# A change to a kernel

A Trainium2 kernel in Tile. Each change is traced through the code before it is run; then its result is given, and at the end why.

## The inputs

From the reference program:

~~~python
D_MODEL = 2048
BATCH = 1
SEQ = 256
DEPTH = 2
DIFF_HEADS = 8
DIFF_HD = 64
DIFF_VD = 2 * DIFF_HD
DIFF_W = DIFF_HEADS * DIFF_VD
Q_BLOCK = 128
ROPE_THETA = 10000.0
LRU_W = 512
LRU_BLOCKS = 8
LRU_BD = LRU_W // LRU_BLOCKS
CONV_W = 4
LRU_C = 8.0
GLA_HEADS = 4
GLA_DK = 64
GLA_DV = 128
GLA_KW = GLA_HEADS * GLA_DK
GLA_VW = GLA_HEADS * GLA_DV
GLA_RANK = 16
GLA_NORMALIZER = 16.0
GLA_CHUNK = 64
D_MIX = DIFF_W + LRU_W + GLA_VW
IN_SIZES = (DIFF_HEADS * 2 * DIFF_HD, DIFF_HEADS * 2 * DIFF_HD, DIFF_W,
            LRU_W, LRU_W,
            GLA_KW, GLA_KW, GLA_VW, GLA_VW, GLA_RANK)
N_IN = sum(IN_SIZES)
D_FF = -(-8 * D_MODEL // (3 * 256)) * 256
NORM_EPS = 1e-6
kernel_name = 'hybrid_diffattn_rglru_gla_parallel_heads'
_first_inputs = setup_inputs
_narrow_inputs = setup_inputs
~~~

The reference program's inputs, by name, type and shape:

~~~text
x: float32 [1, 256, 2048]
pre_mix_norm: float32 [2, 2048]
post_mix_norm: float32 [2, 2048]
pre_ffn_norm: float32 [2, 2048]
post_ffn_norm: float32 [2, 2048]
w_in: float32 [2, 2048, 5648]
w_out: float32 [2, 2048, 2048]
lambda_q1: float32 [2, 64]
lambda_k1: float32 [2, 64]
lambda_q2: float32 [2, 64]
lambda_k2: float32 [2, 64]
diff_subln: float32 [2, 128]
conv_w: float32 [2, 4, 512]
conv_b: float32 [2, 512]
w_rgate: float32 [2, 8, 64, 64]
b_rgate: float32 [2, 512]
w_igate: float32 [2, 8, 64, 64]
b_igate: float32 [2, 512]
lru_lambda: float32 [2, 512]
w_gla_gate_up: float32 [2, 16, 256]
b_gla_gate: float32 [2, 256]
gla_norm: float32 [2, 128]
w_ffn_gate: float32 [2, 2048, 5632]
w_ffn_up: float32 [2, 2048, 5632]
w_ffn_down: float32 [2, 5632, 2048]
~~~

## The kernel

This version passes the check below. Parts that the changes do not touch are left out, as marked.

~~~python
import math
from collections import Counter
from contextlib import ExitStack
import concourse.bass as bass
import concourse.tile as tile
from concourse import mybir
from concourse._compat import with_exitstack
from concourse.masks import make_identity
F32 = mybir.dt.float32
F32R = mybir.dt.float32r
BF16 = mybir.dt.bfloat16
I32 = mybir.dt.int32
U32 = mybir.dt.uint32
AF = mybir.ActivationFunctionType
ALU = mybir.AluOpType
AX = mybir.AxisListType
P = 128
S = 256
NT = 2
D = 2048
DC = D // P
F = 5632
DEPTH = 2
EPS = 1e-6
NEG = -1e30
NV = 136
V_PREMIX, V_PREFFN, V_CONVW, V_CONVB, V_BR, V_BI, V_LAM, V_BG, V_GN, V_SUB = (
    0, 32, 64, 96, 104, 112, 120, 128, 132, 134)
B_Q, B_K, B_V = ((0, 512), (512, 512)), ((1024, 512), (1536, 512)), ((2048, 512), (2560, 512))
B_LG, B_LX, B_QK, B_GV, B_GO0, B_GO1 = (3072, 512), (3584, 512), (4096, 512), (4608, 512), (5120, 264), (5384, 264)
IN_ORDER = (B_Q[0], B_K[0], B_V[0], B_Q[1], B_K[1], B_V[1], B_LX, B_QK, B_GO0, B_GO1, B_GV, B_LG)
OUT_CHUNKS = (0, 1, 2, 3, 4, 5, 6, 7, 12, 13, 14, 15, 8, 9, 10, 11)
FFN_PARTS = ((0, 4), (4, 8), (8, 11))
NRAW = 4
NHI = 10
LOOK = 8
SKEW = 6
W_X = 20.0
X_AT = 4
W_NORM = (3.2, 4.5)
W_NB = 1.0
class Lane:
    def __init__(self):
        self.clk, self.jobs, self.free, self.done, self.use = 0.0, [], {}, {}, Counter()
    def add(self, rank, gen):
        job = [rank, gen, 0.0, None, 0.0, None]
        self.jobs.append(job)
        self._next(job)
    def _next(self, job):
        try:
            wait, job[3], job[4], job[5] = next(job[1])
            job[2] = self.clk + wait
        except StopIteration:
            self.jobs.remove(job)
    def _at(self, job):
        if job[5] is not None and not job[5]():
            return math.inf
        return max(job[2], self.free.get(job[3], 0.0))
    def _run(self, job):
        if job[3] is not None:
            self.free[job[3]] = self.clk + job[4]
        self._next(job)
    def tick(self, n=2):
        for _ in range(n):
            ready = [j for j in self.jobs if self._at(j) <= self.clk]
            if ready:
                self._run(min(ready, key=lambda j: j[0]))
    def idle(self):
        self.clk += 0.1
        self.tick()
    def require(self, *names):
        while not all(self.done.get(n) for n in names):
            job = min(self.jobs, key=self._at)
            assert self._at(job) < math.inf, [(j[0], j[1].__name__, j[1].gi_frame.f_lineno, j[3]) for j in self.jobs]
            self.clk = max(self.clk, self._at(job))
            self._run(job)
    def has(self, *names):
        return lambda: all(self.done.get(n) for n in names)
HELD = math.inf
class Engine:
    def __init__(self, lane, engine, fixed, per):
        self.lane, self.engine, self.fixed, self.per, self.free = lane, engine, fixed, per, 0.0
    def __getattr__(self, name):
        def issue(*args, **kwargs):
            out = kwargs.get("out", args[0] if args else None)
            start = max(self.free, self.lane.clk)
            self.free = start + self.fixed + self.per * math.prod(out.shape[1:])
            return getattr(self.engine, name)(*args, **kwargs)
        return issue
    def through(self, lag=0.25, tag=None, hold=0.0, cond=None):
        return (max(0.0, self.free - self.lane.clk) + lag, tag, hold, cond)
NOW = (0.0, None, 0.0, None)
def after(us):
    return (us, None, 0.0, None)
@with_exitstack
def tile_hybrid_trunk(ctx, tc, x, xT, w_in, w_out, w_gate, w_up, w_down, post_norms, lams,
                      vecs, wbd, w_gup, ropes, out):
    nc = tc.nc
    PS = bass.MemoryType.PSUM
    lane = Lane()
    done = lane.done
    dve, act = Engine(lane, nc.vector, 0.13, 1.05e-3), Engine(lane, nc.scalar, 0.12, 0.83e-3)
    ctx.enter_context(tc.manual_schedule())
    cst = ctx.enter_context(tc.tile_pool(name="cst", bufs=1))
    pw = ctx.enter_context(tc.tile_pool(name="pw", bufs=1))
    pm = ctx.enter_context(tc.tile_pool(name="pm", bufs=1))
    pt = ctx.enter_context(tc.tile_pool(name="pt", bufs=4))
    pp = ctx.enter_context(tc.tile_pool(name="pp", bufs=1, space=PS))
    vec = cst.tile([P, NV], F32, tag="vec", name="vec")
    nc.sync.dma_start(out=vec, in_=vecs)
    xs = [cst.tile([P, D], F32, tag=f"x{t}", name=f"x{t}") for t in range(NT)]
    rope = cst.tile([P, 2, NT, 64], F32, tag="rope", name="rope")
    ident = cst.tile([P, P], F32, tag="ident", name="ident")
    make_identity(nc, ident)
    ident_b = cst.tile([P, P], BF16, tag="identb", name="ident_b")
    nc.gpsimd.tensor_copy(ident_b, ident)
    cmask = cst.tile([P, P], BF16, tag="cmask", name="cmask")
    nc.gpsimd.memset(cmask, 0.0)
    nc.gpsimd.affine_select(out=cmask, in_=cmask, compare_op=ALU.is_ge, fill=NEG, base=0,
                            pattern=[[-1, P]], channel_multiplier=1)
    keep_f = pt.tile([P, 512], F32, tag="junk", name="keep_f", bufs=1)[:, :P]
    nc.gpsimd.memset(keep_f, 1.0)
    nc.gpsimd.affine_select(out=keep_f, in_=keep_f, compare_op=ALU.is_ge, fill=0.0, base=0,
                            pattern=[[1, P]], channel_multiplier=-1)
    nc.gpsimd.memset(keep_f[0:64, 64:128], 0.0)
    keep = cst.tile([P, P], U32, tag="keep", name="keep")
    nc.gpsimd.tensor_copy(keep, keep_f)
    cont = cst.tile([P, S], F32, tag="cont", name="cont")
    nc.gpsimd.memset(cont, 1.0)
    nc.gpsimd.memset(cont.rearrange("p (c j) -> p c j", j=64)[:, :, 0:1], 0.0)
    def vcol(base, l, n, i):
        j = base + l * n + i
        return vec[:, j:j + 1]
    blocks = []
    for l in range(DEPTH):
        blocks += [(w_in[l][:, n0:n0 + n], range(DC)) for n0, n in IN_ORDER]
        cols = [slice(b * 512, (b + 1) * 512) for b in range(4)]
        blocks += [(w_out[l][:, c], OUT_CHUNKS) for c in cols]
        for f0, f1 in FFN_PARTS:
# ... lines 140 to 143 left out
    for src, chunks in blocks:
        starts.append(2 * len(pieces))
        pieces += [(src, chunks[i]) for i in range(0, len(chunks), 2)]
    raws, parts_of = [], []
    before_load, before_split = {}, {}
    def load():
        src, c = pieces[len(raws)]
        before_load.pop(len(raws), lambda: None)()
        n = src.shape[1]
        raw = pw.tile([P, 2, 512], F32, tag="raw", name="raw", bufs=NRAW)[:, :, :n]
        nc.sync.dma_start(out=raw, in_=src[c * P:(c + 2) * P, :].rearrange("(c p) n -> p c n", p=P))
        raws.append(raw)
    def split():
        j = len(parts_of)
# ... lines 158 to 162 left out
        hi = pw.tile([P, 512], F32R, tag="hi", name="hi", bufs=NHI)[:, :n]
        lo = pw.tile([P, 512], F32R, tag="lo", name="lo", bufs=NHI)[:, :n]
        act.copy(hi, r)
        dve.free = max(dve.free, act.free)
        dve.tensor_tensor(out=lo, in0=r, in1=hi.bitcast(F32), op=ALU.subtract)
        parts_of.append((hi, lo))
        if j % 2 and len(raws) < len(pieces):
            load()
    def feed(upto):
        while len(parts_of) < min(upto, 2 * len(pieces)):
            split()
    turn = [0]
    def block(ah, al, nm, evac, skew=0, need=None, fresh=False):
        src, chunks = blocks[turn[0]]
        base = starts[turn[0]]
        turn[0] += 1
        n = src.shape[1]
        acc = [pp.tile([P, 512], F32, tag="acc", name=nm, bufs=4)[:, :n] for _ in range(NT)]
        last = len(chunks) - 1
        at = [0, 0]
        def unit(t):
            i = at[t]
            c = chunks[i]
            if need is not None:
                lane.require(need(c))
            feed(base + i + 1)
            hi, lo = parts_of[base + i]
            sl = slice(t * P, (t + 1) * P)
            nc.tensor.matmul(acc[t], ah[:, c, sl], hi, start=(i == 0), stop=False)
            nc.tensor.matmul(acc[t], ah[:, c, sl], lo, start=False, stop=False)
            nc.tensor.matmul(acc[t], al[:, c, sl], hi, start=False, stop=(i == last))
            lane.clk += 3 * (n / 2400 + 0.0025)
            at[t] += 1
            if i == last:
                evac(t, acc[t])
            if n == 512 or i % 2:
                lane.tick()
            feed(base + min(at) + LOOK)
        if not fresh:
            for step in range(len(chunks) + skew):
                for t in range(NT):
                    if 0 <= step - skew * t <= last:
                        unit(t)
            return
        while min(at) <= last:
            able = [t for t in range(NT) if at[t] <= last and at[0] - at[1] < (LOOK if t == 0 else 99)
                    and done.get(("h", t, at[t]), math.inf) <= lane.clk]
            if able:
                unit(min(able, key=lambda t: at[t]))
            else:
                lane.idle()
    def rsqrt(y, ss, n, inv, pre=None):
        v = pt.tile([P, n], F32, tag=f"rs_v{n}", name="rs_v", bufs=2)
        if pre is None:
            dve.tensor_scalar(v, ss, inv, EPS, op0=ALU.mult, op1=ALU.add)
        else:
            dve.scalar_tensor_tensor(out=v, in0=ss, scalar=inv, in1=pre,
                                           op0=ALU.mult, op1=ALU.mult)
            yield NOW
            dve.tensor_scalar(v, v, EPS, None, op0=ALU.add)
        yield NOW
        i1 = pt.tile([P, n], I32, tag=f"rs_i{n}", name="rs_i", bufs=2)
        dve.tensor_scalar(i1, v.bitcast(I32), 1, None, op0=ALU.logical_shift_right)
        yield NOW
        dve.tensor_scalar(y.bitcast(I32), i1, -1, 0x5F3759DF, op0=ALU.mult, op1=ALU.add)
        q = pt.tile([P, n], F32, tag=f"rs_q{n}", name="rs_q", bufs=2)
        for _ in range(3):
# ... lines 230 to 237 left out
        yield NOW
    def split_scaled(hi, lo, src, scale):
        if scale is None:
            act.copy(hi, src)
            dve.tensor_tensor(out=lo, in0=src, in1=hi.bitcast(F32), op=ALU.subtract)
        else:
            act.activation(hi, src, AF.Copy, scale=scale)
            dve.scalar_tensor_tensor(out=lo, in0=src, scalar=scale, in1=hi.bitcast(F32),
                                           op0=ALU.mult, op1=ALU.subtract)
    def turned(src, tag, name):
        if tag == "sc":
            tp = pp.tile([P, 2, 512], F32, tag="sc", name=name, bufs=1)[:, 0, :]
        else:
            tp = pp.tile([P, 512], F32, tag=tag, name=name, bufs=1)
        tp = tp.rearrange("p (c t) -> p c t", c=4)
        for c in range(4):
            nc.tensor.transpose(tp[:, c, :], src[:, c * P:(c + 1) * P], ident)
        lane.clk += 0.44
        return tp
    def parts(name):
        return pm.tile([P, DC, S], F32R, tag="big", name=name, bufs=5)
    def s4(name):
        return pm.tile([P, 4, S], F32, tag="s4", name=name, bufs=NS4)
    def wide(name, tag="rp"):
        return pm.tile([P, 512], F32, tag=tag, name=name, bufs={"rp": 3, "e": 2, "on": 1}[tag])
    def token_scale(sc):
        ss = pt.tile([P, NT, 4], F32, tag="ssx", name="ssx", bufs=2)
        for b in range(4):
            for t in range(NT):
                junk = pt.tile([P, 512], F32, tag="junk", name="junk", bufs=1)
                act.activation(junk, xs[t][:, b * 512:(b + 1) * 512], AF.Square,
                                     accum_out=ss[:, t, b:b + 1])
                yield NOW
        s1 = pt.tile([P, NT], F32, tag="ss2", name="ss2", bufs=2)
        dve.tensor_reduce(out=s1, in_=ss, axis=AX.X, op=ALU.add)
        yield NOW
        yield from rsqrt(sc, s1, NT, 1.0 / D)
        done["scale"] = done.get("scale", 0) + 1
    n_scales = [0]
    def new_scale():
        n_scales[0] += 1
        sc = pt.tile([P, NT], F32, tag="scale", name="scale", bufs=2)
        return sc, [sc[:, t:t + 1] for t in range(NT)]
    def scale_known():
        while done.get("scale", 0) < n_scales[0]:
            lane.idle()
    def load_gain(i, sl):
        g = pm.tile([P, 512], F32, tag="gain", name="gain")
        nc.gpsimd.dma_start(out=g, in_=post_norms[i:i + 1, sl].to_broadcast([P, 512]))
        return g
    def boundary(t, mw, ssb, gain0, hh, hl):
        s1 = pt.tile([P, 1], F32, tag="ss1", name="ss1")
        dve.tensor_reduce(out=s1, in_=ssb[t], axis=AX.X, op=ALU.add)
        dve.tensor_scalar(s1, s1, 1.0 / D, EPS, op0=ALU.mult, op1=ALU.add)
        act.sqrt(s1, s1)
        r = pt.tile([P, 1], F32, tag="rpost", name="rpost")
        dve.reciprocal(r, s1)
        def add(b):
            sl = slice(b * 512, (b + 1) * 512)
            dve.scalar_tensor_tensor(out=xs[t][:, sl], in0=mw[:, t, sl], scalar=r,
                                           in1=xs[t][:, sl], op0=ALU.mult, op1=ALU.add)
            if gain0 is None:
                (nc.scalar if b % 2 else nc.sync).dma_start(out=out[t * P:(t + 1) * P, sl], in_=xs[t][:, sl])
        if gain0 is None:
            for b in range(4):
                add(b)
            return
        add(0)
        add(1)
        for b, tag in enumerate(("tr", "o", "sc", "tr")):
            yield (W_NORM[t] if b == 0 else W_NB), tag, 1.6, None
            tp = turned(xs[t][:, b * 512:(b + 1) * 512], tag, name="tpx")
            for c in range(4):
                cc, ts = 4 * b + c, slice(t * P, (t + 1) * P)
                split_scaled(hh[:, cc, ts], hl[:, cc, ts], tp[:, c, :],
                             vec[:, gain0 + cc:gain0 + cc + 1])
                done["h", t, cc] = lane.clk + 0.8 + 0.3 * c
            if b < 2:
                add(b + 2)
    def finish(b, mw, ssb, gain, nxt, add=False):
        sl = slice(b * 512, (b + 1) * 512)
        def evac(t, acc):
            m = mw[:, t, sl]
            if add:
                dve.tensor_tensor(out=m, in0=m, in1=acc, op=ALU.add)
                acc = m
            junk = pt.tile([P, 512], F32, tag="junk", name="junk", bufs=1)
            act.activation(junk, acc, AF.Square, accum_out=ssb[t][:, b:b + 1])
            dve.tensor_tensor(out=m, in0=acc, in1=gain, op=ALU.mult)
            if b == 2 and t == 1:
                w = pt.tile([P, 1], F32, tag="warm", name="warm", bufs=1)
                act.sqrt(w, ssb[1][:, 2:3])
            if b == 3:
                lane.add(-2 + t, boundary(t, mw, ssb, *nxt))
        return evac
    def next_norm(gain0):
        for k in [k for k in done if k[0] == "h"]:
            del done[k]
        return [gain0, parts("hh"), parts("hl")]
    hh, hl = parts("hh"), parts("hl")
    xts = {}
    def load_xT(p):
        xts[p] = pm.tile([P, 2, S], F32, tag="s4", name="xt", bufs=NS4)
        nc.sync.dma_start(out=xts[p], in_=xT[2 * p * P:(2 * p + 2) * P, :].rearrange("(c p) t -> p c t", p=P))
    def split_xT(p):
        for c in range(2):
            cc = 2 * p + c
            split_scaled(hh[:, cc, :], hl[:, cc, :], xts[p][:, c, :], vec[:, V_PREMIX + cc:V_PREMIX + cc + 1])
    def load_x(p):
        t, sl = p % 2, slice(p // 2 * 512, p // 2 * 512 + 512)
        nc.sync.dma_start(out=xs[t][:, sl], in_=x[t * P:(t + 1) * P, sl])
        if p == 0:
            nc.sync.dma_start(out=rope, in_=ropes)
    for p in range(DC // 2):
        before_load[p] = lambda p=p: (load_xT(p), p >= X_AT and load_x(p - X_AT))
        before_split[2 * p] = lambda p=p: split_xT(p)
        if p >= DC // 2 - X_AT:
            before_load[X_AT + p] = lambda p=p: load_x(p)
    for _ in range(NRAW):
        load()
    for l in range(DEPTH):
# ... lines 359 to 361 left out
        nlam = pt.tile([P, 1], F32, tag="nlam", name="nlam", bufs=2)
        subw = pt.tile([P, 1], F32, tag="subw", name="subw", bufs=2)
        sp4 = pt.tile([P, 4], F32, tag="sp4", name="sp4", bufs=2)
        nbg = pt.tile([P, 2], F32, tag="nbg", name="nbg", bufs=2)
        wg = pm.tile([P, 2, 4, P], F32, tag="wbd", name="wg")
        wgu = pm.tile([16, S], F32, tag="wgu", name="wgu")
        def small_parameters():
# ... lines 369 to 374 left out
            lsum = pt.tile([P, 2], F32, tag="lsum", name="lsum", bufs=1)
            yield NOW
            dve.tensor_reduce(out=lsum, in_=lamt[:, 4:6], axis=AX.X, op=ALU.add)
            yield after(1.0)
            lexp = pt.tile([P, 2], F32, tag="lexp", name="lexp", bufs=1)
            act.activation(lexp, lsum, AF.Exp)
            ay = pt.tile([P, 4], F32, tag="l4", name="ay", bufs=5)
            lv = vec[:, V_LAM + 4 * l:V_LAM + 4 * l + 4]
            act.activation(ay, lv, AF.Abs)
            act.activation(ay, ay, AF.Exp, scale=-1.0)
            yield after(2.0)
            dve.tensor_scalar(nlam, lexp[:, 1:2], lexp[:, 0:1], -lam_init,
                                    op0=ALU.subtract, op1=ALU.add)
            dve.tensor_scalar(subw, vcol(V_SUB, l, 1, 0), 1.0 - lam_init, None, op0=ALU.mult)
            dve.tensor_scalar(nbg, vec[:, V_BG + 2 * l:V_BG + 2 * l + 2], -1.0, None, op0=ALU.mult)
            az, az2, apoly = (pt.tile([P, 4], F32, tag="l4", name="az", bufs=5) for _ in range(3))
            dve.tensor_scalar(az, ay, 2.0, None, op0=ALU.add)
# ... lines 392 to 403 left out
            dve.scalar_tensor_tensor(out=apoly, in0=apoly, scalar=1.0, in1=az,
                                           op0=ALU.add, op1=ALU.mult)
            dve.tensor_scalar(sp4, lv, -1.0, 0.0, op0=ALU.mult, op1=ALU.max)
            yield NOW
            dve.scalar_tensor_tensor(out=sp4, in0=apoly, scalar=2.0, in1=sp4,
                                           op0=ALU.mult, op1=ALU.add)
            yield NOW
            dve.tensor_scalar(sp4, sp4, 4.0, None, op0=ALU.mult)
            done[l, "small"] = True
        def each(rank, early, rest, *args):
            made = [None, None]
            def evac(t, acc):
                if t == 0:
                    scale_known()
                made[t] = early(t, acc)
                if t == 1 and rest is not None:
                    lane.add(rank, rest(made, *args))
            return evac
        def rotate(t, acc):
            a3 = acc.rearrange("p (g d) -> p g d", d=64)
# ... lines 424 to 427 left out
            for h in range(2):
                so, si = slice(32 * h, 32 * h + 32), slice(32 * (1 - h), 32 * (1 - h) + 32)
                sin = rope[:, 1, t:t + 1, so].to_broadcast([P, 8, 32])
                dve.scalar_tensor_tensor(out=t2[:, :, so], in0=a3[:, :, si], scalar=s2[t],
                                               in1=sin, op0=ALU.mult, op1=ALU.mult)
            dve.tensor_tensor(out=t1, in0=t1, in1=t2, op=ALU.add)
            return t1.rearrange("p g d -> p (g d)")
        def ready(made, name):
            done[name] = True
            yield NOW
        def rotated(made, o, scale, name):
            for t in range(NT):
                yield dve.through(0.25, "tr", 1.0) if t == 0 else act.through(0.0, "tr", 1.0)
                tp = turned(made[t], "tr", name="tpq")
                act.mul(o[:, :, t * P:(t + 1) * P], tp, scale)
            done[name] = True
        def scaled(func, dst=None):
            def early(t, acc):
                o = wide("sb") if dst is None else dst(t)
                act.activation(o, acc, func, scale=s2[t])
                return o
            return early
        def attention(g, qt, qT, kT, v):
            nk = (qt + 1) * P
            rsum = pt.tile([P, 4, 2], F32, tag="rsum", name="rsum")
            ssq = pt.tile([P, 4], F32, tag="ssq", name="ssq")
            po = []
            def head(h):
                prev = (l, g, qt, h - 1) if h else (l, g, 0, 3) if qt else (l, g - 1, 1, 3)
                yield 0.3, None, 0.0, lane.has((l, "q", g), (l, "k", g), (l, "v", g), (l, "small"), (prev, "s"))
                yield 0.0, "sc", HELD, lambda: lane.use["e"] < 2
                done[(l, g, qt, h), "s"] = True
                lane.use["e"] += 1
                sps = pp.tile([P, 2, 512], F32, tag="sc", name="sps", bufs=1)
                for m in range(2):
                    r0 = slice(64 * m, 64 * m + 64)
                    nc.tensor.matmul(sps[:, m, :nk], qT[r0, h, qt * P:(qt + 1) * P],
                                     kT[r0, h, :nk], start=True, stop=False)
                    nc.tensor.matmul(sps[:, m, qt * P:nk], ident_b, cmask, start=False, stop=True)
                lane.clk += 0.55 if qt == 0 else 0.98
                yield after(0.3)
                nm = pt.tile([P, 2], F32, tag="nm", name="nm")
                dve.tensor_reduce(out=nm, in_=sps[:, :, :nk], axis=AX.X, op=ALU.max, negate=True)
                yield dve.through()
                e = wide("e", "e").rearrange("p (m k) -> p m k", m=2)
                esum = pt.tile([P, 2], F32, tag="esum", name="esum")
                for m in range(2):
                    act.activation(e[:, m, :nk], sps[:, m, :nk], AF.Exp, bias=nm[:, m:m + 1],
                                         accum_out=esum[:, m:m + 1])
                lane.free["sc"] = act.free + W_SC
                yield act.through()
                dve.reciprocal(rsum[:, h, :], esum)
                yield NOW
                ncf = pt.tile([P, 1], F32, tag="ncf", name="ncf")
# ... lines 482 to 488 left out
                tp = pp.tile([P, 2, P], F32, tag="tr", name="tpa", bufs=1)
# ... lines 490 to 493 left out
                aT = pt.tile([P, 2, P], F32, tag="aT", name="aT", bufs=2)
# ... lines 495 to 497 left out
                if h == 0:
                    po.append(pp.tile([P, 4, P], F32, tag="o", name="po", bufs=1))
# ... lines 500 to 506 left out
                junk = pt.tile([P, 512], F32, tag="junk", name="junk", bufs=1)[:, :P]
# ... lines 508 to 510 left out
            def norm():
                yield 0.0, None, 0.0, lane.has(*(((l, g, qt, h), "end") for h in range(4)))
                r0sq = pt.tile([P, 4], F32, tag="r0sq", name="r0sq", bufs=2)
                dve.tensor_tensor(out=r0sq, in0=rsum[:, :, 0], in1=rsum[:, :, 0], op=ALU.mult)
                rr = pt.tile([P, 4], F32, tag="rr", name="rr", bufs=2)
# ... lines 516 to 532 left out
        def lru_x(made, tiles):
            lru = tiles["lru"] = pm.tile([P, 4, 4, S], F32, tag="big", name="lru", bufs=5)
# ... lines 535 to 552 left out
            for gi, gate in enumerate((tau, ig)):
                for c2 in range(2):
                    yield dve.through(0.25, "sc", HELD, lane.has((l, "small")))
                    ps = pp.tile([P, 2, 512], F32, tag="sc", name="psg", bufs=1)
# ... lines 557 to 590 left out
        def lru_g(made, tiles):
            for t in range(NT):
                yield act.through(0.25, "tr", 2.0, lane.has((l, "hs")))
                hs = tiles["hs"]
                tp = turned(made[t], "tr", name="tp_lg")
                sl = slice(t * P, (t + 1) * P)
                dve.tensor_tensor(out=hs[:, :, sl], in0=hs[:, :, sl], in1=tp, op=ALU.mult)
                yield dve.through()
                split_scaled(yh[:, 8:12, sl], yl[:, 8:12, sl], hs[:, :, sl], None)
                done[l, "lru", t] = True
        def gla_qk(made, tiles):
            yield act.through(0.25, None, 0.0, lane.has((l, "y", 0, 1)))
            qkT = tiles["qkT"] = s4("qkT")
            for t in range(NT):
                yield act.through(0.0, "tr", 1.0)
                tp = turned(made[t], "tr", name="tp_gqk")
                act.copy(qkT[:, :, t * P:(t + 1) * P], tp)
                lane.free["tr"] = act.free + W_TR
            done[l, "qkT"] = True
        def gla_gates(made, tiles):
            lr = tiles["lr"]
            yield act.through(0.25, "tr", 1.2)
            tpl = pp.tile([16, NT, P], F32, tag="tr", name="tpl", bufs=1)
# ... lines 614 to 616 left out
            lrT = pt.tile([16, NT, P], F32, tag="lrT", name="lrT", bufs=1)
            act.copy(lrT, tpl)
            yield act.through(0.25, "sc", HELD, lane.has((l, "small"), (l, "qkT")))
            pz = pp.tile([P, 2, 512], F32, tag="sc", name="pz", bufs=1)
# ... lines 621 to 641 left out
            nlast = pt.tile([P, 2, 4], F32, tag="nlast", name="nlast", bufs=1)
# ... lines 643 to 645 left out
            dec = tiles["dec"] = pt.tile([P, 2, 4], F32, tag="dec", name="dec", bufs=1)
# ... lines 647 to 674 left out
            for t in range(NT):
                yield dve.through(0.25, "sc", HELD)
                ps = pp.tile([P, 2, 512], F32, tag="sc", name="psa", bufs=1)
                for h in range(4):
                    r0, a, sl = slice(64 * (h % 2), 64 * (h % 2) + 64), h // 2, slice(t * P, (t + 1) * P)
                    nc.tensor.matmul(ps[:, h % 2, a * P:(a + 1) * P], enb[r0, a, sl], eb[r0, a, sl],
                                     start=True, stop=True)
                lane.clk += 0.87
                yield after(0.3)
                for h in range(4):
                    dve.copy_predicated(att[:, t, h, :], keep, ps[:, h % 2, h // 2 * P:(h // 2 + 1) * P])
                lane.free["sc"] = dve.free + W_SC
            yield 0.3, "tr", 1.5, None
            tpk = pp.tile([P, NT, 2, P], F32, tag="tr", name="tpk", bufs=1)
            for t in range(NT):
                for a in range(2):
                    nc.tensor.transpose(tpk[:, t, a, :], ekd[:, a, t * P:(t + 1) * P], ident)
            lane.clk += 0.44
            act.copy(kn, tpk)
            done[l, "kn"] = True
        def gla_out(made, tiles):
            vg, sgo = tiles["vg"], tiles["sgo"]
            st = [None]
            for c in range(3):
                yield dve.through(0.25, "tr", HELD, lane.has((l, "kn")))
                kn, dec, eb, att = (tiles[k] for k in ("kn", "dec", "eb", "att"))
                rk, t = slice(64 * (c % 2), 64 * (c % 2) + 64), c // 2
                pk = pp.tile([P, 2, P], F32, tag="tr", name="pk", bufs=1)
                for h in range(4):
                    r0, a = slice(64 * (h % 2), 64 * (h % 2) + 64), h // 2
                    nc.tensor.matmul(pk[r0, a, :], kn[rk, t, a, r0], vg[rk, t, h * P:(h + 1) * P],
                                     start=True, stop=True)
                lane.clk += 0.87
                yield after(0.3)
                sn = tiles["states"][c]
                if c == 0:
                    dve.tensor_copy(sn, pk)
                else:
                    for a in range(2):
                        dve.scalar_tensor_tensor(out=sn[:, a, :], in0=st[-1][:, a, :],
                                                       scalar=dec[:, a, c:c + 1], in1=pk[:, a, :],
                                                       op0=ALU.mult, op1=ALU.add)
                lane.free["tr"] = dve.free + W_TR
                st.append(sn)
            for t in range(NT):
                yield dve.through(0.25, "sc", HELD, lambda: lane.use["e"] < 2)
                pb = pp.tile([P, 2, 512], F32, tag="sc", name="pog", bufs=1)
                po = [pb[:, h % 2, h // 2 * P:(h // 2 + 1) * P] for h in range(4)]
                for h in range(4):
                    r0, a = slice(64 * (h % 2), 64 * (h % 2) + 64), h // 2
                    vh = vg[:, t, h * P:(h + 1) * P]
                    for m in ((slice(0, 64), slice(64, P)) if t == 0 else (slice(0, P),)):
                        nc.tensor.matmul(po[h][m], att[:, t, h, m], vh, start=True,
                                         stop=(t == 0 and m.start == 0))
                        for c in (2 * t, 2 * t + 1):
                            ro = slice(64 * (c % 2), 64 * (c % 2) + 64)
                            if c > 0 and m.start <= ro.start < m.stop:
                                nc.tensor.matmul(po[h][ro], eb[r0, a, 64 * c:64 * c + 64], st[c][r0, a, :],
                                                 start=False, stop=True)
                lane.use["e"] += 1
                lane.clk += 1.9 if t == 1 else 2.2
                yield after(0.4)
                ssq = pt.tile([P, 4], F32, tag="ssq", name="ssq")
                for h in range(4):
                    junk = pt.tile([P, 512], F32, tag="junk", name="junk", bufs=1)[:, :P]
# ... lines 740 to 742 left out
                rr = pt.tile([P, 4], F32, tag="rr", name="rr", bufs=2)
# ... lines 744 to 746 left out
                for h in range(4):
                    dve.scalar_tensor_tensor(out=on[:, h * P:(h + 1) * P], in0=po[h], scalar=rr[:, h:h + 1],
                                                   in1=sgo[:, t, h * P:(h + 1) * P], op0=ALU.mult, op1=ALU.mult)
                lane.free["sc"] = dve.free
                yield dve.through(0.25, "tr", 2.0)
                tp = turned(on, "tr", name="tpog")
                lane.use["e"] -= 1
                sl = slice(t * P, (t + 1) * P)
                split_scaled(yh[:, 12:16, sl], yl[:, 12:16, sl], tp, vcol(V_GN, l, 1, 0))
            done[l, "gla"] = True
        def in_block(evac, n0, fresh=False):
            block(hh, hl, f"in{n0}", evac, fresh=fresh)
        if l == 0:
            lane.add(1, chain(after(W_X), token_scale(sc)))
        else:
            lane.add(1, chain((0.0, None, 0.0, lane.has(("h", 1, DC - 1))), token_scale(sc)))
        tiles = {}
        for g in range(2):
            qT, kT, v = s4("qT"), s4("kT"), s4("v")
            v = v.rearrange("p a b -> p (a b)").rearrange("p (t n) -> p t n", t=NT)
            if l == 0 and g == 0:
                held = []
                in_block(lambda t, acc: held.append(acc), B_Q[0][0])
                ev = each(0, rotate, rotated, qT, 0.125, (l, "q", g))
                kv = each(0, rotate, rotated, kT, 1.0, (l, "k", g))
                lane.add(6, small_parameters())
                def held_back():
                    yield 0.0, None, 0.0, lambda: "scale" in done
                    ev(0, held[0])
                    yield after(2.0)
                    ev(1, held[1])
                    done["held"] = True
                def late(t, acc):
                    lane.require("held")
                    kv(t, acc)
                lane.add(1, held_back())
                in_block(late, B_K[0][0])
            else:
                in_block(each(0, rotate, rotated, qT, 0.125, (l, "q", g)), B_Q[g][0], fresh=(g == 0))
                if g == 0:
                    lane.add(6, small_parameters())
                in_block(each(0, rotate, rotated, kT, 1.0, (l, "k", g)), B_K[g][0])
            in_block(each(0, scaled(AF.Copy, lambda t: v[:, t, :]), ready, (l, "v", g)), B_V[g][0])
            if g == 0:
                yh, yl = parts("yh"), parts("yl")
            for qt in range(NT):
                attention(g, qt, qT, kT, v)
        in_block(each(4, scaled(AF.Copy), lru_x, tiles), B_LX[0])
        def qk(t, acc):
            lane.require((l, "xp"))
            return scaled(AF.Copy)(t, acc)
        def lg(t, acc):
            lane.require((l, "cum"))
            return scaled(AF.Gelu_apprx_tanh)(t, acc)
        in_block(each(1, qk, gla_qk, tiles), B_QK[0])
        def rows(name, *needs):
            if name not in tiles:
                lane.require(*needs)
                tiles[name] = s4(name).rearrange("p a b -> p (a b)").rearrange("p (t n) -> p t n", t=NT)
            return tiles[name]
        lr = tiles["lr"] = pt.tile([P, NT, 16], F32, tag="lr", name="lr", bufs=1)
        def low_rank(t, acc):
            act.activation(lr[:, t, :], acc[:, 248:264], AF.Copy, scale=s2[t])
            act.activation(tiles["sgo"][:, t, 264:512], acc[:, 0:248], AF.Silu, scale=s2[t])
        in_block(each(3, scaled(AF.Silu, lambda t: rows("sgo", (l, "y", 0, 1))[:, t, 0:264]), None), B_GO0[0])
        in_block(each(3, low_rank, gla_gates, tiles), B_GO1[0])
        in_block(each(3, scaled(AF.Copy, lambda t: rows("vg", (l, "y", 1, 1), (l, "xc"))[:, t, :]), gla_out, tiles), B_GV[0])
        in_block(each(2, lg, lru_g, tiles), B_LG[0])
        def y_ready(c):
            if c < 8:
                return (l, "y", c // 4, 1)
            return (l, "lru", 1) if c < 12 else (l, "gla")
        mw = pm.tile([P, NT, D], F32, tag="big", name="mw", bufs=5)
        ssb = [pt.tile([P, 4], F32, tag="ssb", name="ssb") for _ in range(NT)]
        nxt = None
        for b in range(4):
            gain = load_gain(2 * l, slice(b * 512, (b + 1) * 512))
            if b == 3:
                nxt = next_norm(V_PREFFN + 16 * l)
            block(yh, yl, f"op{b}", finish(b, mw, ssb, gain, nxt), SKEW if b == 3 else 0, need=y_ready)
        hh, hl = nxt[1:]
        sf, s2f = new_scale()
        lane.add(1, chain((0.0, None, 0.0, lane.has(("h", 1, DC - 1))), token_scale(sf)))
        mw = pm.tile([P, NT, D], F32, tag="big", name="mw", bufs=5)
        ssb = [pt.tile([P, 4], F32, tag="ssb", name="ssb") for _ in range(NT)]
        for part, (f0, f1) in enumerate(FFN_PARTS):
            uh, ul = parts("uh"), parts("ul")
            for f in range(f0, f1):
                sg = [None, None]
                def gate(t, acc):
                    if t == 0:
                        scale_known()
                    sg[t] = wide("sg", ("rp", "e")[f % 2])
                    act.activation(sg[t], acc, AF.Silu, scale=s2f[t])
                def up(t, acc):
                    dve.scalar_tensor_tensor(out=sg[t], in0=acc, scalar=s2f[t], in1=sg[t],
                                                   op0=ALU.mult, op1=ALU.mult)
                    if t == 1:
                        lane.add(0, hidden(f - f0, f, sg, uh, ul))
                def hidden(c4, f, sg, uh, ul):
                    for t in range(NT):
                        tag = "tr" if t == 0 else "o"
                        yield (dve.through(0.25, tag, 2.0) if t == 0 else (0.0, tag, 2.0, None))
                        tp = turned(sg[t], tag, name="tpu")
                        split_scaled(uh[:, 4 * c4:4 * c4 + 4, t * P:(t + 1) * P],
                                     ul[:, 4 * c4:4 * c4 + 4, t * P:(t + 1) * P], tp, None)
                    done[l, "hid", f] = True
                block(hh, hl, "gate", gate, fresh=(f == 0))
                block(hh, hl, "up", up)
            for b in range(4):
                sl = slice(b * 512, (b + 1) * 512)
                def keep_rows(t, acc):
                    m = mw[:, t, sl]
                    if part == 0:
                        dve.tensor_copy(m, acc)
                    else:
                        dve.tensor_tensor(out=m, in0=m, in1=acc, op=ALU.add)
                evac = keep_rows
                if part == len(FFN_PARTS) - 1:
                    gain = load_gain(2 * l + 1, sl)
                    if b == 3:
                        nxt = [None, None, None] if l + 1 == DEPTH else next_norm(V_PREMIX + 16 * (l + 1))
                    evac = finish(b, mw, ssb, gain, nxt, add=True)
                block(uh, ul, "down", evac, SKEW if part == len(FFN_PARTS) - 1 and b == 3 else 0,
                      need=lambda c: (l, "hid", f0 + c // 4))
        hh, hl = nxt[1:]
def chain(first, job):
    yield first
    yield from job
NS4 = 6
W_SC = 0.0
W_TR = 0.0
W_SM = 0.25
W_AT = 0.25
def kernel(**inputs):
# ... lines 882 to 885 left out
    L = DEPTH
    def cols(v, per):
        return v.reshape(L * per, P).T
    vecs = np.concatenate([
        cols(a["pre_mix_norm"], 16), cols(a["pre_ffn_norm"], 16), cols(a["conv_w"], 16),
        cols(a["conv_b"], 4), cols(a["b_rgate"], 4), cols(a["b_igate"], 4), cols(a["lru_lambda"], 4),
        cols(a["b_gla_gate"], 2), cols(a["gla_norm"], 1), cols(a["diff_subln"], 1)], axis=1)
    wbd = np.zeros((L, P, 2, 4, P), np.float32)
    for gi, name in enumerate(("w_rgate", "w_igate")):
        w = a[name].reshape(L, 4, 2, 64, 64)
        for j in range(2):
            wbd[:, 64 * j:64 * j + 64, gi, :, 64 * j:64 * j + 64] = w[:, :, j].transpose(0, 2, 1, 3)
    lams = np.stack([a["lambda_q1"], a["lambda_k1"], a["lambda_q2"], a["lambda_k2"]], axis=1)
    post = np.stack([a["post_mix_norm"], a["post_ffn_norm"]], axis=1).reshape(2 * L, D)
    inv = (np.float32(10000.0) ** (-np.arange(0, 64, 2, dtype=np.float32) / np.float32(64))).astype(np.float32)
    ang = np.arange(S, dtype=np.float32)[:, None] * inv[None, :]
# ... lines 902 to 912 left out
    for name, v in host.items():
        arrays[f"in_{name}_dram"] = v
        args.append(nc.dram_tensor(f"in_{name}_dram", v.shape, mybir.dt.from_np(v.dtype), kind="ExternalInput").ap())
    args.append(nc.dram_tensor("out_0_dram", (S, D), F32, kind="ExternalOutput").ap())
    with tile.TileContext(nc) as tc:
        tile_hybrid_trunk(tc, *args)
    r = run_bass_kernel_spmd(nc, [arrays], core_ids=[0])
    return r.results[0]["out_0_dram"].reshape(1, S, D)
~~~

## The check

Each version is built for the chip and then run in the instruction-level simulator with its race detector on. The run must end, and the outputs must be finite and agree with the reference within bounds. A version can fail by a data race, a semaphore race, a deadlock, NaN or inf, wrong values, a read of memory that it has not written, or a refusal by the build. The simulator fills memory that was never written with NaN and refuses most reads of bytes that still belong to an earlier tile. Tile gives a tile its slot at its first write; tiles of one tag take their slots in the order in which the code first writes them, while other ready work may be reordered; a deadlock over slots is found when the kernel is built.

## Change 1, to the kernel above

~~~diff
--- before.py
+++ after.py
@@ -37,8 +37,10 @@
 SKEW = 6
 W_X = 20.0
 X_AT = 4
-W_NORM = (3.2, 4.5)
-W_NB = 1.0
+W_NORM = 0.25
+LOOK_F = 4
+LOOK_S = 9
+TAIL = 7
 class Lane:
     def __init__(self):
         self.clk, self.jobs, self.free, self.done, self.use = 0.0, [], {}, {}, Counter()
@@ -197,7 +199,12 @@
                 evac(t, acc[t])
             if n == 512 or i % 2:
                 lane.tick()
-            feed(base + min(at) + LOOK)
+            if skew:
+                feed(base + min(min(at) + LOOK_S, last + 1 + TAIL))
+            elif fresh and ("h", 1, 7) not in done:
+                feed(base + min(at[0] + LOOK_F, min(at) + LOOK_S))
+            else:
+                feed(base + min(at) + LOOK)
         if not fresh:
             for step in range(len(chunks) + skew):
                 for t in range(NT):
@@ -285,17 +292,20 @@
         g = pm.tile([P, 512], F32, tag="gain", name="gain")
         nc.gpsimd.dma_start(out=g, in_=post_norms[i:i + 1, sl].to_broadcast([P, 512]))
         return g
-    def boundary(t, mw, ssb, gain0, hh, hl):
+    def boundary(t, rows, mw, ssb, gain, gain0, hh, hl):
         s1 = pt.tile([P, 1], F32, tag="ss1", name="ss1")
-        dve.tensor_reduce(out=s1, in_=ssb[t], axis=AX.X, op=ALU.add)
-        dve.tensor_scalar(s1, s1, 1.0 / D, EPS, op0=ALU.mult, op1=ALU.add)
+        dve.free = max(dve.free, act.free)
+        dve.tensor_scalar(s1, ssb[t][:, 3:4], 1.0 / D, ssb[t][:, 4:5], op0=ALU.mult, op1=ALU.add)
         act.sqrt(s1, s1)
+        dve.tensor_tensor(out=mw[:, t, 3 * 512:], in0=rows, in1=gain, op=ALU.mult)
         r = pt.tile([P, 1], F32, tag="rpost", name="rpost")
         dve.reciprocal(r, s1)
+        ready = []
         def add(b):
             sl = slice(b * 512, (b + 1) * 512)
             dve.scalar_tensor_tensor(out=xs[t][:, sl], in0=mw[:, t, sl], scalar=r,
-                                           in1=xs[t][:, sl], op0=ALU.mult, op1=ALU.add)
+                                     in1=xs[t][:, sl], op0=ALU.mult, op1=ALU.add)
+            ready.append(dve.free)
             if gain0 is None:
                 (nc.scalar if b % 2 else nc.sync).dma_start(out=out[t * P:(t + 1) * P, sl], in_=xs[t][:, sl])
         if gain0 is None:
@@ -305,13 +315,18 @@
         add(0)
         add(1)
         for b, tag in enumerate(("tr", "o", "sc", "tr")):
-            yield (W_NORM[t] if b == 0 else W_NB), tag, 1.6, None
+            yield (ready[b] - lane.clk + W_NORM, tag, HELD, None)
             tp = turned(xs[t][:, b * 512:(b + 1) * 512], tag, name="tpx")
-            for c in range(4):
-                cc, ts = 4 * b + c, slice(t * P, (t + 1) * P)
-                split_scaled(hh[:, cc, ts], hl[:, cc, ts], tp[:, c, :],
-                             vec[:, gain0 + cc:gain0 + cc + 1])
-                done["h", t, cc] = lane.clk + 0.8 + 0.3 * c
+            ts = slice(t * P, (t + 1) * P)
+            for cc in range(4 * b, 4 * b + 4):
+                act.activation(hh[:, cc, ts], tp[:, cc % 4, :], AF.Copy, scale=vec[:, gain0 + cc:gain0 + cc + 1])
+            dve.free = max(dve.free, act.free)
+            for cc in range(4 * b, 4 * b + 4):
+                dve.scalar_tensor_tensor(out=hl[:, cc, ts], in0=tp[:, cc % 4, :],
+                                         scalar=vec[:, gain0 + cc:gain0 + cc + 1],
+                                         in1=hh[:, cc, ts].bitcast(F32), op0=ALU.mult, op1=ALU.subtract)
+                done["h", t, cc] = dve.free
+            lane.free[tag] = dve.free
             if b < 2:
                 add(b + 2)
     def finish(b, mw, ssb, gain, nxt, add=False):
@@ -320,15 +335,21 @@
             m = mw[:, t, sl]
             if add:
                 dve.tensor_tensor(out=m, in0=m, in1=acc, op=ALU.add)
+                act.free = max(act.free, dve.free)
                 acc = m
             junk = pt.tile([P, 512], F32, tag="junk", name="junk", bufs=1)
             act.activation(junk, acc, AF.Square, accum_out=ssb[t][:, b:b + 1])
+            if b == 3:
+                lane.add(-2 + t, boundary(t, acc, mw, ssb, gain, *nxt))
+                return
             dve.tensor_tensor(out=m, in0=acc, in1=gain, op=ALU.mult)
-            if b == 2 and t == 1:
-                w = pt.tile([P, 1], F32, tag="warm", name="warm", bufs=1)
-                act.sqrt(w, ssb[1][:, 2:3])
-            if b == 3:
-                lane.add(-2 + t, boundary(t, mw, ssb, *nxt))
+            if b == 2:
+                rest = ssb[t][:, 4:5]
+                dve.tensor_reduce(out=rest, in_=ssb[t][:, 0:3], axis=AX.X, op=ALU.add)
+                dve.tensor_scalar(rest, rest, 1.0 / D, EPS, op0=ALU.mult, op1=ALU.add)
+                if t == 1:
+                    w = pt.tile([P, 1], F32, tag="warm", name="warm", bufs=1)
+                    act.sqrt(w, rest)
         return evac
     def next_norm(gain0):
         for k in [k for k in done if k[0] == "h"]:
@@ -817,7 +838,7 @@
                 return (l, "y", c // 4, 1)
             return (l, "lru", 1) if c < 12 else (l, "gla")
         mw = pm.tile([P, NT, D], F32, tag="big", name="mw", bufs=5)
-        ssb = [pt.tile([P, 4], F32, tag="ssb", name="ssb") for _ in range(NT)]
+        ssb = [pt.tile([P, 5], F32, tag="ssb", name="ssb") for _ in range(NT)]
         nxt = None
         for b in range(4):
             gain = load_gain(2 * l, slice(b * 512, (b + 1) * 512))
@@ -828,7 +849,7 @@
         sf, s2f = new_scale()
         lane.add(1, chain((0.0, None, 0.0, lane.has(("h", 1, DC - 1))), token_scale(sf)))
         mw = pm.tile([P, NT, D], F32, tag="big", name="mw", bufs=5)
-        ssb = [pt.tile([P, 4], F32, tag="ssb", name="ssb") for _ in range(NT)]
+        ssb = [pt.tile([P, 5], F32, tag="ssb", name="ssb") for _ in range(NT)]
         for part, (f0, f1) in enumerate(FFN_PARTS):
             uh, ul = parts("uh"), parts("ul")
             for f in range(f0, f1):
~~~

### Trace

1. The diff, hunk by hunk.
 - Constants: `W_NORM` becomes the scalar 0.25, `W_NB` goes, and `LOOK_F = 4`, `LOOK_S = 9`, `TAIL = 7` are new.
 - `block`/`unit`: the look-ahead passed to `feed` has three forms. It touches tags `hi`, `lo` (NHI = 10) and `raw` (NRAW = 4).
 - `boundary` head: new arguments `rows`, `gain`. `s1` is built from `ssb` columns 3 and 4, and the product into `mw[:, t, 1536:]` moves here.
 - `boundary` loop: yields use `ready[b]` and HELD. Four `hh` writes come first, then four `hl` writes, from PSUM tags `tr`, `o`, `sc`.
 - `finish`: b == 3 starts `boundary` and returns. b == 2 reduces columns 0:3 into column 4, and the warm-up sqrt reads column 4.
 - The two `ssb` allocations grow from [P,4] to [P,5].

2. Look-ahead against ten `hi`/`lo` slots. Part j takes the slot of part j-10, so every matmul on j-10 must already be written when `split` makes j, or at least not depend on that split or on work queued behind it.
 - Skew form: `feed(base + min(min(at) + LOOK_S, last + 1 + TAIL))` makes at most index base+min+8, which reuses base+min-2. `min(at)` counts chunks consumed by both t, so that part is finished.
 - First trip: at = [1,0], index base+8 reuses base-2, from the previous block, complete.
 - Middle: step 10, after t=1, at = [11,5], index base+13 reuses base+3, consumed.
 - Last: at = [16,16], the cap gives 23, so seven parts of the next block exist.
 - For the 12-chunk last down block the cap is 19, again seven. At the end of the program `feed` clamps at `2 * len(pieces)`.
 No slot is taken early.

3. Does the fresh form overrun? `min(at[0] + LOOK_F, min(at) + LOOK_S)` is also bounded by min+9. In `unit`, `feed(base + i + 1)` with i ≤ at[1]+7 (from `at[0] - at[1] < LOOK`) makes index at[1]+7. After `("h", 1, 7)` exists, the old min+8 applies. A smaller target than what already exists is a no-op, because `feed` only loops while short. Each missing part is still made by `feed(base + i + 1)` before `parts_of[base + i]` is read. The raw loads stay tied to odd j inside `split`, partly left out and unchanged.

4. Is each `ssb` column written before it is read? Columns 0, 1, 2 come from `accum_out=ssb[t][:, b:b + 1]` in blocks b = 0..2. At b == 2, column 4 gets the reduction of 0:3 and then `rest/D + EPS` in place. Column 3 is written by the b == 3 Square directly before `lane.add(-2 + t, boundary(...))`. `lane.add` calls `_next`, so the head of `boundary` is traced there. `s1 = col3/D + col4` equals the old total/D + EPS. Both t finish b = 2 before block b = 3 starts. The ScalarE to VectorE edges, and the VectorE chain through column 4, are waits that Tile generates. The Trainium skill states that VectorE's own pipeline drain does not make a read-after-write safe, so those waits matter; they arise from tracked tile accesses.

5. Operand legality. `tensor_scalar(s1, ssb[:,3:4], 1.0 / D, ssb[:,4:5])` has one immediate and one fp32 [P,1] pointer scalar; the skill's VectorE page allows a [P,1] scalar operand. All operands start at partition 0, so the different-quadrant hang condition cannot occur. `mw = rows * gain` has `rows` in PSUM for the mixer and in SBUF for the FFN, with `gain` in SBUF: at most one PSUM tensor input, which is the limit the PSUM page gives. The `hl` op has `tp` in PSUM and `hh` in SBUF, again one. In the FFN case the output equals `rows` elementwise, same offsets, and Square was written before it.

6. Does `rows` or `gain` outlive its slot? `rows` is `acc` and is read before the first yield of `boundary`, inside the evac, so no later `acc` tile comes first. `gain` (one slot) is read at the same point for t=0 and t=1. The next `load_gain` comes after both. The later `add(b)` calls read `mw`, whose columns 1536: were written in the head. Square on ScalarE and the product on VectorE read one PSUM bank, which would collide if simultaneous; Tile serializes two engines on one bank.

7. `ready[b]` indexing. `add(0)`, `add(1)` make length 2. Stage b=0 runs `add(2)` and stage b=1 runs `add(3)`, so the yields for b = 2 and 3 find entries 2 and 3. With `gain0 is None` all four adds run and the generator ends inside `lane.add`; the job was appended before `_next`, so `jobs.remove` finds it. The local list shadows nothing else used in `boundary`. A negative wait only puts `job[2]` in the past, which `require` meets with `max`.

8. Can HELD stall the lane? `_run` sets `free[tag] = inf` and then resumes the generator. The same resume reaches `lane.free[tag] = dve.free` before the next yield. So the tag is never left infinite between jobs, and `tr` at b = 0 and b = 3 is released each time. The t=0 and t=1 jobs can interleave without a cycle. The `idle` loop in the fresh block advances the clock by 0.1 until `done["h", t, cc] = dve.free`, a finite time, is passed.

9. Are `hh`/`hl` written before the matmuls read them? The h key is set after both writes of that chunk, and `able` needs the key. With b = 0..3 and cc = 4b..4b+3, `tp[:, cc % 4, :]` selects the transposed chunk cc, and `ts` its 128 tokens. `hh` is first written before `hl`, so the order of the two `big` tiles is unchanged. `token_scale` waits on ("h", 1, 15), after `add(3)` has written all of `xs[1]`. For t=0, chunk 15 is not named by that wait, yet the fresh block consumes both t before `scale_known` is called in the t=0 evac.

10. Correction to step 9: the t=0 evac may run before t=1 finishes, and `token_scale` may itself start before that. The wait concerns t=1 only. t=0's `add(3)` runs in its stage b=1. The t=0 job has rank -2 against -1, began six chunks earlier, and contends for the same tags in the same order, so its stage 1 is traced ahead of t=1's stage 3. t=1 needs `tr` twice with `o` and `sc` between, leaving t=0 ample turns. The order holds, and `scale_known` idles until the scale exists.

11. Cross-engine cycles. Every dependence added points to an instruction written earlier: transposes wait on `add`, `hh` on transposes, `hl` on `hh`, and splits on older matmuls. With engine order as written, no cycle forms. The `ssb` growth is four bytes per partition in each tile.

12. Forecast: no fault follows from any printed line. The riskiest new access is the deeper split ahead, index base+min+8 in ten slots, closed by `min(at)` counting both t. Next is the late read of `ssb` column 4, closed by the b == 2 branch that writes it. A pass is expected.

Verdict before the run: it passes the check (chance of passing: 92 in 100).

### Result

The version passed the check.

## Why change 1 passed

A near version deadlocked:

~~~text
DeadlockException: Deadlock detected!
Tile gain_9972 (needed by I-9973, InstDMACopy from kernel.py::293) is waiting for a slot of tag 'gain' (without tag= or offset=, a tile's tag is its name) of pool 'pm' (bufs=1); all of that tag's slots are held by gain_9814.
Tile hi_4193 (needed by I-4195, InstTensorCopy from kernel.py::90) is waiting for a slot of tag 'hi' (without tag= or offset=, a tile's tag is its name) of pool 'pw' (bufs=10); all of that tag's slots are held by hi_4010, hi_4020, hi_4042, hi_4049, hi_4119, hi_4139, hi_4148, hi_4168, hi_4177, hi_4184.
[cut]
~~~

From that version to this one:

~~~diff
--- before.py
+++ after.py
@@ -41,5 +41,5 @@
 LOOK_F = 4
 LOOK_S = 9
-TAIL = 4
+TAIL = 7
 class Lane:
     def __init__(self):
@@ -203,5 +203,5 @@
                 feed(base + min(min(at) + LOOK_S, last + 1 + TAIL))
             elif fresh and ("h", 1, 7) not in done:
-                feed(base + at[0] + LOOK_F)
+                feed(base + min(at[0] + LOOK_F, min(at) + LOOK_S))
             else:
                 feed(base + min(at) + LOOK)
~~~

The easiest break is splitting too far ahead in the ten `hi`/`lo` slots (`NHI = 10`) while token tile 1 lags in the fresh block. Part j reuses the slot of part j-10, so both tiles' matmuls on j-10 must already be written, or at least not depend on that split or on work queued behind it.

The near version fed to `base + at[0] + LOOK_F`, which counts tile 0 only. `at[0] - at[1] < LOOK` lets the lead reach 8 after a unit. At a lead of 7 the last part is at[1]+10, whose slot belongs to part at[1], which tile 1 has not yet read. Its `act.copy(hi, r)` then waits for a matmul written later. That matmul likely depends on `hh` activations for tile 1 queued behind the copy on the strictly in-order ScalarE. The message shows it: `hi_4193` waits while ten `hi` tiles hold every slot. The `gain_9972` wait is likely downstream; the message does not name the pair.

The passing line `min(at[0] + LOOK_F, min(at) + LOOK_S)` caps the last part at min(at)+8, reusing min(at)-2, which both tiles have consumed. The rule comes from the code's slot count and Tile's slot wait in the message. No program was built from the near version, so nothing of it reaches a chip.

The trace in hindsight. The forecast was right. Steps 2 and 3 decided it: index min(at)+8 in ten slots reuses min(at)-2, exactly the bound whose absence deadlocked.

Step 9 is false in "the fresh block consumes both t before `scale_known` is called in the t=0 evac": `unit` calls `evac` when tile 0 reaches chunk 15, and at[1] may then be as low as 8. Step 10 corrects it.

Step 10's "traced ahead of t=1's stage 3" rests on ranks and a six-chunk head start, not a traced schedule. The pass settles that doubt for this build, along with the `ssb` column 4 and HELD questions. The body of `split` is partly left out.

To carry over. When a look-ahead over rotating slots is changed in a loop with two consumers, bound it by the slower consumer's count, and check at the largest allowed lead that the reused part has had both reads written.
